# A change to a kernel

A Trainium2 kernel in raw Bass. Each change is traced through the code before it is run; then its result is given, and at the end why.

## The inputs

From the reference program:

~~~python
D_MODEL = 2048
BATCH = 1
SEQ = 256
DEPTH = 1
D_MIX = D_MODEL
HG_DK = 128
HG_DV = 128
HG_WIDTH = D_MIX // 2
HG_HEADS = HG_WIDTH // HG_DV
HG_QK = HG_HEADS * HG_DK
GDN_DK = 128
GDN_DV = 128
GDN_WIDTH = D_MIX - HG_WIDTH
GDN_HEADS = GDN_WIDTH // GDN_DV
GDN_QK = GDN_HEADS * GDN_DK
CONV_K = 4
CHUNK = 64
D_FF = 4 * D_MODEL
N_MOD = 6
EPS = 1e-6
HG_COLS = 2 * HG_QK + 2 * HG_WIDTH
GDN_CONV_CH = 2 * GDN_QK + GDN_WIDTH
GDN_COLS = GDN_CONV_CH + GDN_WIDTH + 2 * GDN_HEADS
IN_COLS = HG_COLS + GDN_COLS
MEM_LEN = 256
HEAD_DIM = 64
A_WIDTH = 3 * D_MODEL // 8
A_HEADS = A_WIDTH // HEAD_DIM
A_PATTERNS = ((128, 1), (512, 4), (2048, 16))
B_WIDTH = D_MODEL // 4
B_HEADS = B_WIDTH // HEAD_DIM
BLOCK_Q = 128
C_HEADS = 4
C_VW = 3 * D_MODEL // 8
C_DV = C_VW // C_HEADS
C_DK = C_DV // 2
C_KW = C_HEADS * C_DK
C_GATE_RANK = 16
C_GATE_TAU = 16.0
C_CHUNK = 64
MIX_WIDTH = A_WIDTH + B_WIDTH + C_VW
PROJ_WIDTH = sum(PROJ_SPLITS)
CROSS_HEADS = 4
CROSS_DH = 128
CONV_W = 3
def setup_inputs(seed=0):
    out = dict(first_inputs(seed))
    for name, value in second_inputs(seed + 1).items():
        if name != "x":
            out[name + "_2"] = value
    return out
def setup_inputs(seed=0):
    import zlib
    import numpy as np
    out = dict(_drawn_inputs(seed))
    spreads = {}
    factors = {'post_mix_norm': 2.737,
     'pre_ffn_norm': 2.821,
     'post_ffn_norm': 2.968,
     'hg_norm': 3.543,
     'gdn_norm': 4.416,
     'mem_norm_2': 7.797,
     'f_bias_2': 64.0,
     'c_gate_b_2': 4.271,
     'c_norm_2': 3.324,
     'norm_cross_2': 8.0,
     'conv_b_2': 36.177,
     'norm_ffn_2': 8.0}
    for name, (base, spread) in spreads.items():
        noise = np.random.default_rng([zlib.crc32(name.encode()), seed]).standard_normal(out[name].shape)
        drawn = base * np.exp(spread * noise) if base else spread * noise
        out[name] = __import__('jax').numpy.asarray(drawn.astype(out[name].dtype))
    for name, factor in factors.items():
        out[name] = (out[name] * factor).astype(out[name].dtype)
    return out
~~~

## The kernel

This version passes the check below. Parts that the changes do not touch are left out, as marked.

~~~python
import numpy as np
import concourse.bass as bass
from concourse import mybir
from contextlib import ExitStack
F32 = mybir.dt.float32
F32R = mybir.dt.float32r
U8 = mybir.dt.uint8
ALU = mybir.AluOpType
ACT = mybir.ActivationFunctionType
AX = mybir.AxisListType.X
ds = bass.ds
D, T = 2048, 256
KT = D // 128
TT = T // 128
CH = 128
H1, DH = 8, 128
GRP = H1 * DH
# ... lines 18 to 20 left out
AH, BH, HD = 12, 8, 64
# ... lines 22 to 27 left out
UW = 1024
RAWN, SPN = 4, 4
LEVELS = (1, 2, 4, 8, 16, 32, 64)
FAR = -1.0e30
NMASK = 2 * len(LEVELS) - 1
def mod_loads(row, kt, *positions):
    return {j: [(row, kt + n, 0)] for n, j in enumerate(positions)}
FILL_AFTER = 1
class Chunk:
    def __init__(self, w, row0, col0, kn, width, lhs, out, row_step=0, col_step=0, ada=None, phase=None, mid=0, pair=False,
                 fill=(), turned=None, mods=None, cont=False):
        self.w, self.row0, self.col0, self.kn, self.width = w, row0, col0, kn, width
        self.lhs, self.out, self.row_step, self.col_step = lhs, out, row_step, col_step
        self.ada, self.phase, self.mid = ada, phase, mid
        self.tiles = None
        self.fill = fill
        self.mod_sums, self.cont, self.between = mods or {}, cont, {}
# ... lines 45 to 58 left out
def number(segments, first_sums):
    u, n, done, signals = 0, len(first_sums), [3] * 4, [3, 3, 3, 0]
# ... lines 61 to 63 left out
    ada = 0
    for iters, chunks in segments:
        for i in range(iters):
            for c in chunks:
# ... lines 68 to 84 left out
                now["end"] = dict(u=u, done=list(done), banks=c.banks, width=c.width, half=c.half, out=c.out,
                                  col=c.out[2] + i * c.out[3])
# ... lines 87 to 109 left out
def shape_constants():
    a, b = np.arange(128)[:, None], np.arange(128)[None, :]
    f = np.stack([a == b, a >= 0 * b, a <= b, a > b], 1).astype(np.float32)
    neg_t = np.where(a <= b, 0.0, FAR).astype(np.float32)
# ... lines 114 to 120 stand in the diff
    bucket = np.where(d < 16, d, np.minimum(large, 31))
    count = (d <= 128).astype(int) + (d % 4 == 0) + (d % 16 == 0)
    oh = np.zeros((33, 384), np.float32)
    for j in range(384):
        if d[j] >= 0 and count[j] > 0:
            oh[bucket[j], j] = 1.0
# ... lines 127 to 133 stand in the diff
        def S(name):
            if name not in sems:
                sems[name] = ctx.enter_context(nc.semaphore(name))
            return sems[name]
        def psb(name, shape, dt=F32):
            return ctx.enter_context(nc.sbuf_tensor(name, shape, dt))
        def region(*parts):
            with ExitStack() as r:
                return [r.enter_context(nc.sbuf_tensor(*p)) for p in parts]
# ... lines 143 to 146 left out
        MOD = psb("modulation", [128, 4, D])
        CF = psb("tables", [128, 6, 128])
        CM = psb("masks", [128, NMASK, 128], U8)
        COLS = psb("columns", [128, 384])
        ROWS = psb("small_rows", [128, 496])
# ... lines 152 to 154 left out
        QK21 = QK21T[:, :]
# ... lines 156 to 158 left out
        THIN_T = psb("narrow_turned", [NARROW, T])
        psb("spacing", [128, 80])
# ... lines 161 to 169 stand in the diff
            ("lhs2_high", [128, KT, T], F32R), ("lhs2_low", [128, KT, T], F32R),
            ("x2_rows", [128, TT, D], F32), ("y_rows", [128, TT, D], F32),
            ("hid_high", [128, 8, T], F32R), ("hid_low", [128, 8, T], F32R), ("hid_rows", [128, TT, UW], F32),
            ("vec", [128, D], F32))
        _, _, _, P2 = region(("q0", [128, KT, T], F32R), ("q1", [128, KT, T], F32R), ("q2", [128, TT, D], F32),
                             ("proj2", [128, TT, INC2], F32))
        _, _, _, P2R = region(("r0", [128, KT, T], F32R), ("r1", [128, KT, T], F32R), ("r2", [128, TT, D], F32),
                              ("proj2_turned", [128, TT, INC2], F32R))
        _, _, _, _, MEM_HERE = region(("s0", [128, KT, T], F32R), ("s1", [128, KT, T], F32R), ("s2", [128, TT, D], F32),
                                      ("s3", [128, TT, D], F32), ("memory_here", [128, KT, T], F32))
        VALUES_KEPT = MEM_HERE[:, 0:2, :]
# ... lines 181 to 191 stand in the diff
            return Chunk(a[name], row0, col0, kn, width, lhs, outp, **kw)
        first = (LH, LL)
# ... lines 194 to 201 left out
        def in1(j, phase=None, ada=None, k0=0, kn=KT, add=False, mods=None, cont=False):
            return ck("w_in", 128 * k0, j * UW, kn, UW, [z[:, k0:k0 + kn, :] for z in first],
                      ("add" if add else "copy", P, j * UW, 0), phase=phase, ada=ada, mods=mods, cont=cont)
        def up1(c, step=0, phase=None, ada=None):
            return ck("w_ff1", 0, c * UW, KT, UW, second, ("relu", NAT, 0, 0), col_step=step * UW, phase=phase, ada=ada)
        def down1(c, step=0, phase=None, ada=(None, None), lhs=hid, second_half="none"):
            return [ck("w_ff2", c * UW, h * UW, 8, UW, lhs, ("add", Y, h * UW, 0), row_step=step * UW,
                       phase=phase if h == 0 else second_half, ada=ada[h]) for h in range(2)]
# ... lines 210 to 217 left out
        def down2(c, step=0, phase=None, lhs=hid, second_half="none"):
            kn = min(8, (DFF2 - c * UW) // 128)
            return [ck("w_down_2", c * UW, h * UW, kn, UW, lhs, ("add", X, h * UW, 0), row_step=step * UW,
                       phase=phase if h == 0 else second_half) for h in range(2)]
        MEM_KV = MOD[:, 2, :]
        MEM_ROWS = P[:, 0, 0:TT * D].rearrange("p (t d) -> p t d", t=TT)
        MEM_TURNED = P[:, 1, 0:KT * T].rearrange("p (k t) -> p k t", k=KT)
        MEM_SPARE = P[:, 1, 0:D]
# ... lines 226 to 241 stand in the diff
                     in1(K2, "conv_key_end", in_ada[5], k0=G2_AT, kn=G2_N, add=True),
# ... lines 243 to 249 stand in the diff
            "ffn1": [(1, [up1(0, phase="norm_ffn1", ada=mod_loads(3, 4, 3, 5, 6, 7))]), (1, [up1(1, phase="hid1_first", ada=mod_loads(3, 8, 0, 1, 2, 3))]),
                     (6, down1(0, 1, "hid_wait") + [up1(2, 1, "hid1")]),
                     (1, down1(6, phase="hid_wait", ada=(mod_loads(3, 12, 1, 3), mod_loads(3, 14, 1, 3)), second_half="hid1_tail")),
# ... lines 253 to 261 left out
        stages["ffn2"] += [(3, down2(0, 1, "hid_wait") + up2(2, 1, ("hid2_gates", "hid2_values"))),
                           (1, down2(3, phase="hid_wait") + up2(5, 0, ("hid2", None))),
# ... lines 264 to 270 stand in the diff
                  stages["ffn2"][-1][1][-1]):
            c.staggered = True
        for c in stages["cq"][0][1]:
# ... lines 274 to 292 left out
        for name, part in stages.items():
            if stop == "in" :
                break
            segs += part
            if name == {"mx": "mix2"}.get(stop, stop):
# ... lines 298 to 304 stand in the diff
        round_of, r = {}, 0
        for nm, k in (("norm_in", 8), ("conv1", 4), ("mem", 8), ("conv0", 4), ("conv2", 4), ("mix1", 8), ("norm_ffn1", 8), ("hid1", 28), ("hid1_last", 4), ("norm_in2", 8),
# ... lines 307 to 310 left out
        def sp_chunk(sp, c, i):
            n = c.at["n"]
            def load(dst, src, whole=True):
                nonlocal n
                if n >= RAWN:
                    kind, value = RELEASE[n - RAWN]
                    sp.wait_ge(S(dict(lo="low_made", ada="ada_used", mod="mod_summing", native="native_used")[kind]),
# ... lines 318 to 320 left out
            for k in range(0, c.kn, 2):
# ... lines 322 to 329 left out
                elif c.pair:
                    for j in range(m):
                        row = r0 + 128 * j
# ... lines 333 to 345 left out
                for x in range(c.ada_after(k // 2)):
# ... lines 347 to 350 left out
                    row, kt, _ = c.ada[k // 2][x]
                    x0 = (2 + row) * D
                    load(RAW[:, n % RAWN, :, :].rearrange("p j n -> p (j n)"), a["w_ada"][128 * kt:128 * kt + 128, x0:x0 + D])
        def first_load(n, q, kt, at=0):
            return mod_pair(RAW[:, n % RAWN, :, :].rearrange("p j n -> p (j n)")[:, at:], q, kt)
        def mod_pair(raw, q, kt):
            k0, nk = GROUPS[q]
            w = 128 * nk
            return (raw[:, 0:2 * w].rearrange("p (c n) -> p c n", c=2),
                    a["w_ada"][128 * kt:128 * kt + 128, 0:2 * D].rearrange("p (c n) -> p c n", c=2)[:, :, 128 * k0:128 * k0 + w])
# ... lines 361 to 370 left out
        def act_chunk(act, c, i, hooks, evac):
            for k in range(c.kn):
# ... lines 373 to 378 left out
                act.activation(WHI[:, u % SPN, 0:c.width], raw_unit(c, n, k),
                               ACT.Copy).then_inc(S("high_made"), 1)
# ... lines 381 to 383 left out
        def dve_chunk(dve, c, i, hooks, evac):
            for k in range(c.kn):
# ... lines 386 to 390 left out
                                  WHI[:, u % SPN, 0:c.width].bitcast(F32), ALU.subtract).then_inc(S("low_made"), 1)
                if c.ada and k % 2 == 1 and k // 2 in c.ada:
# ... lines 393 to 399 stand in the diff
                            dve.wait_ge(S(f"weights_in{m % RAWN}"), landed(m))
                            ada_step(dve, MOD[:, row, :], RAW[:, m % RAWN, :, :].rearrange("p j n -> p (j n)"), kt, done)
# ... lines 402 to 406 left out
        def mod_step(dve, q, kt, m, at=0):
            w = MOD_SUMS[q].shape[1]
# ... lines 409 to 418 stand in the diff
                ins = dve.tensor_scalar(acc, row, c, None, ALU.mult)
            else:
                dve.wait_ge(S("mod_summing"), done)
                ins = dve.scalar_tensor_tensor(out=acc, in0=row, scalar=c, in1=acc, op0=ALU.mult, op1=ALU.add)
            ins.then_inc(S("mod_summing"), 1)
# ... lines 424 to 505 left out
        def act_evac(act, c, i):
            for b, t, h, w, count, (sem, value), col in out_banks(c, i, ("copy", "relu", "scaled")):
# ... lines 508 to 514 left out
                if kind == "scaled":
                    act.activation(o, PS[:, b, 0:w], ACT.Copy, scale=rstd("ffn2_in", t)).then_inc(S(f"bank_free{b}"), 1)
                else:
                    act.activation(o, PS[:, b, 0:w], ACT.Relu if kind == "relu" else ACT.Copy).then_inc(
# ... lines 519 to 525 stand in the diff
                dve.wait_ge(sem, value)
                dve.wait_ge(S("squares_summed"), SQUARES_BEFORE["post_mix"] + b + 4 * (col // UW) + 1)
                dve.tensor_tensor(Y[:, t, col + 512 * h:col + 512 * h + w], PS[:, b, 0:w],
                                  MOD[:, 0, col + 512 * h:col + 512 * h + w], ALU.mult).then_inc(S(f"bank_free{b}"), 1)
            for b, t, h, w, count, (sem, value), col in out_banks(c, i, ("add",)):
# ... lines 531 to 549 left out
        def act_round(act, r, lh, kt0, nk, i=None, step=0):
            act.wait_ge(S("round_ready"), val(r + 1, step, i))
            act.activation(lh[:, kt0:kt0 + nk, :].rearrange("p k t -> p (k t)"), PS[:, 4 + r % 4, 0:nk * T],
                           ACT.Copy).then_inc(S("round_high"), 1)
# ... lines 554 to 580 left out
        def tile_waits(name, *steps):
            def wait(k):
                def f(pe):
                    pe.wait_ge(S("round_free"), round_of[name] + k // 2 + 1)
                return f
            fns = [wait(k) if k % 2 == 0 else None for k in range(KT)]
            for k, f in steps:
                fns[k] = both(f, fns[k]) if fns[k] else f
            return fns
# ... lines 590 to 595 left out
        class Chain:
            n = 0
            def __init__(self, eng):
                self.eng = eng
            def __call__(self, ins):
                Chain.n += 1
                ins.then_inc(S("vector_step"), 1)
                self.eng.wait_ge(S("vector_step"), Chain.n)
        NORMS = ["norm_in", "mem", "hg_heads", "gdn_heads", "post_mix", "pre_ffn", "post_ffn", "mix_in", "gla_heads",
                 "cross_in", "ffn2_in", "final"]
        NSQ = [n for n in NORMS if not n.endswith("heads")]
        JOINT = ("post_mix", "post_ffn", "cross_in", "ffn2_in", "final")
        SQUARES = dict(post_mix=8, pre_ffn=4, post_ffn=6, mix_in=4, cross_in=6, ffn2_in=6, final=6)
# ... lines 609 to 612 left out
        SQUARES_BEFORE = before(lambda n: SQUARES.get(n, TT) if n in NSQ else 0)
# ... lines 614 to 665 left out
        def row_vector(name, cols=D):
            return a[name].rearrange("(o n) -> o n", o=1).to_broadcast([128, cols])
# ... lines 668 to 674 left out
        def sp_first(sp):
            for n, (q, kt, rows) in enumerate(FIRST_LOADS):
# ... lines 677 to 680 left out
                if n == 1:
                    sp.dma_start(XN[:, :, :], a["x"].rearrange("(t p) d -> p t d", p=128)).then_inc(S("x_in"), 16)
# ... lines 683 to 689 left out
        def pool_start(pool):
# ... lines 691 to 706 left out
            pool.memset(MOD[:, 0:3, :], 0.0).then_inc(S("cleared"), 1)
            pool.wait_ge(S("cleared"), 1)
            pool.dma_start(MOD[0:1, 0:3, :].rearrange("o c d -> o (c d)"),
# ... lines 710 to 720 stand in the diff
            if x == 0:
# ... lines 722 to 734 stand in the diff
            pool_gate_row(pool, 3)
            pool.wait_ge(S("round_free"), round_of["mem"] + 8)
# ... lines 737 to 739 left out
        def act_memory_square(t):
            def f(act):
                act.wait_ge(S("mem_in"), 16)
                act.activation(MEM_SPARE, MEM_ROWS[:, t, :], ACT.Square, accum_out=rstd("mem", t)).then_inc(
                    S("squares_summed"), 1)
                act.wait_ge(S("squares_summed"), SQUARES_BEFORE["mem"] + t + 1)
            return f
        def act_memory_scale(t):
            def f(act):
                act.wait_ge(S("rstd_ready"), MEANS_BEFORE["mem"] + t + 1)
                act.activation(MEM_ROWS[:, t, :], MEM_ROWS[:, t, :], ACT.Copy, scale=rstd("mem", t)).then_inc(
                    S("rows_scaled"), 1)
            return f
        def dve_memory_means(dve):
            for t in range(TT):
                dve.wait_ge(S("squares_summed"), SQUARES_BEFORE["mem"] + t + 1)
                stat = rstd("mem", t)
                dve.tensor_scalar(stat, stat, 1.0 / D, EPS, ALU.mult, ALU.add).then_inc(S("mean_ready"), 1)
        def pe_memory_turn(j):
            def f(pe):
                if j == 0:
                    pe.wait_ge(S("rows_scaled"), 2 * TT)
                    pe.wait_ge(S("round_free"), round_of["mem"])
# ... lines 763 to 811 left out
        def act_memory_values(act, v):
            act.wait_ge(S("native_used"), NATIVE_DONE[1 + v])
            act.activation(VALUES_KEPT, PS[:, 6:8, 0:256], ACT.Copy).then_inc(S("native_copied"), 1)
# ... lines 815 to 819 left out
        ROW_VECTORS = [(0, "hg_norm", 128), (128, "gdn_norm", 128), (256, "gdn_a_log", 8), (264, "gdn_dt_bias", 8),
                       (272, "f_bias_2", 8), (296, "c_norm_2", CV)]
        def pe_first(pe):
            def piece(p):
                ci, last = p // 2, p == PIECES - 1
                pe.wait_ge(S(f"first_in{p % 4}"), 16 * (p // 4 + 1))
                for j in range(2):
                    k = 2 * (p % 2) + j
                    pe.wait_ge(S("h_made"), k + 1)
                    for h in range(2):
                        for t in range(TT):
                            b = 2 * h + t
                            if ci and k == 0:
                                pe.wait_ge(S(f"bank_free{b}"), ci)
                            mm = nc.tensor.matmul(PS[:, b, :], XTURN[:, k, 128 * t:128 * t + 128],
# ... lines 835 to 842 stand in the diff
            pe.wait_ge(S("pool_in0"), 9 * 16)
            for s, rows in enumerate((128, 112, 128)):
                nc.tensor.transpose(PS[:, s, 0:rows], STG[0:rows, s, :], CF[0:rows, 0, 0:rows]).then_inc(
# ... lines 846 to 861 left out
        def mod_columns(pe, q, first, count):
            k0, nk = GROUPS[q]
            pe.wait_ge(S("mod_summing"), KT * (q + 1))
            for n in range(first, first + count):
                comp, k = divmod(n, nk)
                x = 16 * comp + k0 + k
                mm = nc.tensor.matmul(PS[:, 7, x:x + 1], MOD_SUMS[q][:, 128 * n:128 * n + 128], ONES[:, 0:1], start=True, stop=True)
            if first + count == 2 * nk:
                mm.then_inc(S("mod_columns"), 1)
        def act_turned_input(act, q, first, count):
            act.wait_ge(S("mod_made"), q + 1)
            for k in range(first, first + count):
                act.activation(LH[:, k, :], XTURN[:, k, :], ACT.Identity, scale=SCALE_COL[:, k:k + 1],
                               bias=SHIFT_COL[:, k:k + 1])
                act.activation(XTURN[:, k, :], XTURN[:, k, :], ACT.Identity, scale=SCALE_COL[:, k:k + 1],
                               bias=SHIFT_COL[:, k:k + 1]).then_inc(S("h_made"), 1)
        def dve_mod_cols(dve, link, q):
            k0, nk = GROUPS[q]
            dve.wait_ge(S("mod_columns"), q + 1)
            cs = slice(k0, k0 + nk)
            link(dve.tensor_tensor(SCALE_COL[:, cs], PS[:, 7, 16 + k0:16 + k0 + nk], BIAS1[:, cs], ALU.add))
            dve.tensor_tensor(SHIFT_COL[:, cs], PS[:, 7, k0:k0 + nk], BIAS0[:, cs], ALU.add)
            dve.scalar_tensor_tensor(out=SCALE_COL[:, cs], in0=SCALE_COL[:, cs], scalar=1.0, in1=GAIN0[:, cs],
                                     op0=ALU.add, op1=ALU.mult).then_inc(S("mod_made"), 1)
        def dve_input_low(dve, first, count):
            for k in range(first, first + count):
                dve.wait_ge(S("h_made"), k + 1)
                dve.tensor_tensor(LL[:, k, :], XTURN[:, k, :], LH[:, k, :].bitcast(F32), ALU.subtract).then_inc(S("x_low"), 1)
# ... lines 890 to 924 left out
        def dve_first(dve):
            link = Chain(dve)
            dve.memset(STG[:, :, :], 0.0).then_inc(S("cleared_by_dve"), 1)
# ... lines 928 to 946 left out
            for n in range(KT // 2, len(FIRST_LOADS)):
                q, kt, _ = FIRST_LOADS[n]
# ... lines 949 to 953 left out
            link(dve.reciprocal(tmp, tmp))
# ... lines 955 to 963 stand in the diff
        class Lane:
# ... lines 965 to 1170 left out
        CN, QK_PAIR, XT, _ = Lb
# ... lines 1172 to 1226 left out
        def conv_at(fns, *places):
            for eng, make in (("pe", pe_conv), ("act", act_conv), ("dve", dve_conv)):
                hooks = fns.setdefault(eng, [])
                hooks += [None] * (max(at for at, _, _ in places) + 1 - len(hooks))
                for at, n, x in places:
                    hooks[at] = both(hooks[at], make(n, x)) if hooks[at] else make(n, x)
            return fns
# ... lines 1234 to 1367 left out
        def pe_mix1(pe):
# ... lines 1369 to 1410 left out
        def act_keys(act):
            act.wait_ge(S("native_used"), NATIVE_DONE[0])
            act.wait_ge(S("decay_keys"), HG.TOTAL["keys"])
            act.activation(KEYS_KEPT, bank_cols(2, 2), ACT.Copy).then_inc(S("native_copied"), 1)
# ... lines 1415 to 1426 left out
        def act_mix1(act):
# ... lines 1428 to 1438 left out
            act.activation(LB[:, 0, :], bank_cols(4, 4), ACT.Copy).then_inc(S("hg_queries"), 1)
            in_turn(ACT_PLAN, h=HG.act(act), g=act_delta(act), r=act_hg_rest(act),
                    k=act_keys(act))
# ... lines 1442 to 1448 stand in the diff
                m = MIX_LOAD + kt
                dve.wait_ge(S(f"weights_in{m % RAWN}"), landed(m))
                ada_step(dve, MOD[:, 2, :], RAW[:, m % RAWN, :, :].rearrange("p j n -> p (j n)"), kt, ADA_IN + kt)
# ... lines 1452 to 1461 left out
        def dve_gate_args(dve):
            link = Chain(dve)
# ... lines 1464 to 1470 stand in the diff
            dve.tensor_tensor(GATES[:, 2:4, :], GATES[:, 0:2, :], GATES[:, 8:10, :], ALU.max).then_inc(S("gate_args"), 1)
# ... lines 1472 to 1588 left out
        def pe_gdn_split(pe):
            pe_split(pe, "mix1", P, 8, ready=(S("mix1_ready"), 2), first=8, wait=False)
        def act_gdn_split(act):
# ... lines 1592 to 1614 left out
        def act_narrow_high(act, n, parts, w):
            act.wait_ge(S("narrow_in"), 16 * parts)
            act.activation(THIN_HI[:, :, 0:w], THIN[:, :, 0:w], ACT.Copy).then_inc(S("narrow_high_made"), 1)
        def dve_narrow_low(dve, n, w):
            dve.wait_ge(S("narrow_high_made"), n + 1)
            dve.tensor_tensor(THIN_LO[:, :, 0:w], THIN[:, :, 0:w], THIN_HI[:, :, 0:w].bitcast(F32),
                              ALU.subtract).then_inc(S("narrow_low_made"), 1)
        def pe_narrow(pe, n, lhs, w, rounds):
            pe.wait_ge(S("narrow_low_made"), n + 1)
            pe.wait_ge(S("round_free"), rounds)
            lh, ll = lhs
            o = PS[0:w, 4, 0:T]
            for k in range(KT):
                nc.tensor.matmul(o, THIN_HI[:, k, 0:w], lh[:, k, :], start=(k == 0), stop=False)
                nc.tensor.matmul(o, THIN_HI[:, k, 0:w], ll[:, k, :], start=False, stop=False)
                mm = nc.tensor.matmul(o, THIN_LO[:, k, 0:w], lh[:, k, :], start=False, stop=(k == KT - 1))
            mm.then_inc(S("narrow_ready"), 1)
        def act_narrow_copy(act, n, w):
            act.wait_ge(S("narrow_ready"), n + 1)
            act.activation(THIN_T[0:w, :], PS[0:w, 4, 0:T], ACT.Copy).then_inc(S("narrow_copied"), 1)
# ... lines 1635 to 1639 left out
        def dve_narrow_take(dve, n, dst, w, c0):
            dve.wait_ge(S("narrow_rows"), n + 1)
            dve.tensor_copy(dst, PS[:, 5, 0:TT * w].rearrange("p (t n) -> p t n", t=TT)[:, :, c0:w]).then_inc(
                S("narrow_taken"), 1)
        TAIL2 = INC2 - 8
        def in_gate():
            def low(k):
                return lambda pe: pe.wait_ge(S("x_low"), k + 1)
            def dve_first_low(dve):
                dve_mod_cols(dve, Chain(dve), 1)
                dve_input_low(dve, 4, 2)
# ... lines 1651 to 1670 stand in the diff
            return conv_at(dict(pe=[None] * 5 + [lambda pe: pe_narrow(pe, 0, first, NARROW1, round_of["conv1"] + 2)],
                                act=[None, None, act_memory_scale(0), act_memory_scale(1)],
                                dve=[dve_memory_means]), (1, 1, 2), (3, 1, 3))
# ... lines 1674 to 1680 stand in the diff
        def gdn_silu():
            return conv_at(dict(act=[None] * 4 + [act_silu(1, 0), act_silu(1, 1), act_silu(0, 0), act_silu(0, 1), None,
# ... lines 1683 to 1718 left out
        def pe_mod_sum(pe, row, steps, copied):
            pe.wait_ge(S("ada_used"), steps)
            if copied:
                pe.wait_ge(S("mod_copied"), copied)
            else:
                pe.wait_ge(S("round_free"), round_of["mix1"] + 8)
            for b in range(4):
                mm = nc.tensor.matmul(PS[:, 4 + b, :], ONES, MOD[:, row, 512 * b:512 * b + 512], start=True, stop=True)
            mm.then_inc(S("mod_summed"), 1)
# ... lines 1728 to 1760 left out
        def late_turn(name, part, first, nk):
            def f(pe):
                if first == 0:
                    pe.wait_ge(S("squares_summed"), SQUARES_BEFORE[NORM_OF[name]] + TT)
# ... lines 1765 to 1780 left out
        def late_mean(name):
            def f(dve):
                m = NORMS.index(name)
                stat = SM[:, 2 * m:2 * m + TT]
                dve.wait_ge(S("squares_summed"), SQUARES_BEFORE[name] + SQUARES[name])
                Chain(dve)(dve.tensor_reduce(stat, PARTS[name], AX, ALU.add))
                dve.tensor_scalar(stat, stat, 1.0 / D, EPS, ALU.mult, ALU.add).then_inc(S("mean_ready"), 1)
            return f
# ... lines 1789 to 1815 stand in the diff
            dve.memset(Y[:, :, :], 0.0).then_inc(S("cleared_by_dve"), 1)
            dve.wait_ge(S("cleared_by_dve"), 2)
        norm_ffn1 = norm_steps("norm_ffn1", lambda act: act_squares_pieces(act, "pre_ffn", X), residual_ffn1, MOD[:, 2, :],
# ... lines 1819 to 1839 left out
        for iters, chunks in segs:
            for c in chunks:
                if c.phase and c.phase not in ("none", "hid_wait"):
# ... lines 1843 to 1891 left out
            dve.tensor_tensor(MOD[:, 3, :], bank_cols(4, 4), VEC[:, :], ALU.mult).then_inc(S("mod_copied"), 1)
# ... lines 1893 to 1947 left out
        CSTAT = SM[:, 144:152]
        def pool_mix2(pool):
# ... lines 1950 to 1956 stand in the diff
                pool.dma_start(BIASA[:, h, :], src).then_inc(S("pool_in3"), 16)
# ... lines 1958 to 1962 left out
            pool.dma_start(CROSS_ROW, row_vector("norm_cross_2")).then_inc(S("vecs_in"), 16)
# ... lines 1964 to 1967 left out
        def pe_mix2(pe):
# ... lines 1969 to 1982 left out
            def score(h):
                bq, bk, q, p, _ = head_columns(h)
# ... lines 1985 to 2032 left out
            pe.wait_ge(S("distance_row"), AH)
# ... lines 2034 to 2044 left out
            pe.wait_ge(S("qk2_copied"), 2)
# ... lines 2046 to 2052 stand in the diff
            for r in range(3):
                out_turn(r)
# ... lines 2055 to 2225 left out
        def dve_mix2(dve):
# ... lines 2227 to 2264 left out
                    yield
            dve_narrow_low(dve, 1, NARROW)
# ... lines 2267 to 2273 stand in the diff
                out_low(r)
                yield
# ... lines 2276 to 2537 left out
        for phase, turns in (("hid2_gates", (0, 1)), ("hid2_values", (0, 1)), ("hid2", (4,))):
# ... lines 2539 to 2544 left out
        def hid2_step(value, q, at, nk, apart, last_q=3, hi=L2H, lw=L2L):
# ... lines 2546 to 2556 left out
            def low(dve, n, looped, i, q, nk):
                dve.wait_ge(S("hid_high2"), val(4 * n + q + 1, 4 if looped else 0, i))
                dve.tensor_tensor(lw[:, 2 * q:2 * q + nk, :], GT[:, 2 * q:2 * q + nk, :],
                                  hi[:, 2 * q:2 * q + nk, :].bitcast(F32), ALU.subtract).then_inc(S("hid_low2"), 1)
# ... lines 2561 to 2626 left out
        def wait_hidden(pe, c, i):
            if c.w is a["w_ff2"]:
# ... lines 2629 to 2644 stand in the diff
                  ("ffn1_tail", dict(pe=[None, pe_ffn1_tail], act=[None, None, act_ffn1_tail],
                                     dve=[None, dve_ffn1_gate, None, dve_ffn1_rows])),
# ... lines 2647 to 2698 left out
        def _(sp):
# ... lines 2700 to 2703 left out
        def _(act):
# ... lines 2705 to 2708 left out
        def _(dve):
# ... lines 2710 to 2713 left out
        def _(pe):
# ... lines 2715 to 2717 left out
        def _(pool):
# ... lines 2719 to 2742 left out
        add(name, array if name in _WHOLE else array[0])
# ... lines 2744 to 2755 left out
~~~

## The check

Each version is built for the chip and then run in the instruction-level simulator with its race detector on. The run must end, and the outputs must be finite and agree with the reference within bounds. A version can fail by a data race, a semaphore race, a deadlock, NaN or inf, wrong values, a read of memory that it has not written, or a refusal by the build. The simulator fills memory that was never written with NaN and refuses most reads of bytes that still belong to an earlier tile.

## Change 1, to the kernel above

~~~diff
--- before.py
+++ after.py
@@ -114,7 +114,7 @@
     neg = np.where(b <= a, 0.0, FAR).astype(np.float32)
     f = np.concatenate([f, neg_t[:, None], neg[:, None]], 1)
     lv = [(a // (2 * m) == b // (2 * m)) & (a % (2 * m) < m) & (b % (2 * m) >= m) for m in LEVELS]
-    u = np.stack([a == b] + lv + [x.T for x in lv[1:-1]], 1).astype(np.float32)
+    u = np.stack([a == b] + lv + [x.T for x in lv[1:-1]], 1)
     d = 255 - np.arange(384)
     e = np.maximum(d, 1).astype(np.float32)
     large = 16 + (np.log(e / 16) / np.log(2048 / 16) * 16).astype(np.int32)
@@ -127,7 +127,7 @@
             oh[32, j] = np.log(count[j])
         else:
             oh[32, j] = FAR
-    return f.reshape(128, -1), u.reshape(128, -1), oh
+    return f.reshape(128, -1), u.reshape(128, -1).astype(np.uint8), oh
 def block_pair(nc, a, out, stop=None):
     with ExitStack() as ctx:
         sems = {}
@@ -161,9 +161,10 @@
         IDENT, ONES, UPPER, AFTER, NEG_T, CAUSAL = (CF[:, j, :] for j in range(6))
         LT = [("lhs_high", [128, KT, T], F32R), ("lhs_low", [128, KT, T], F32R)]
         LH, LL, P = region(*LT, ("proj", [128, TT, INC], F32))
-        _, _, XN, _, STG, MASK_ROWS = region(
+        _, _, XN, _, STG = region(
             *[(f"n1_{n}", s, d) for n, s, d in LT], ("x_rows", [128, TT, D], F32), ("half_row", [128, INC - 2 * D], F32),
-            ("column_rows", [128, 3, 128], F32), ("mask_rows", [128, NMASK * 128], F32))
+            ("column_rows", [128, 3, 128], F32))
+        _, SUMS1 = region(("y0", [128, 10, T], F32), ("second_sums", [128, 6 * T], F32))
         _, XTURN = region(("z0", [128, KT, T], F32R), ("x_turned", [128, KT, T], F32))
         (LB,) = region(("scratch", [128, 4, TT * GRP], F32))
         LH2, LL2, X, Y, L2H, L2L, NAT, VEC = region(
@@ -181,11 +182,11 @@
         PS = ctx.enter_context(nc.psum_tensor("banks", [128, 8, 512], F32))
         NARROW1 = 2 * H1
         GROUPS = [(0, 4), (4, 6), (10, 6)]
-        MOD_SUMS = [QK21, MOD[:, 3, 0:1536], MOD[:, 3, 0:1536]]
+        MOD_SUMS = [QK21, SUMS1[:, :], MOD[:, 3, 0:1536]]
         FIRST_LOADS = [(0, 2 * j, 2) for j in range(KT // 2)] + [(1, kt, 1) for kt in range(KT)]
         FIRST_CHUNKS = (5, 4, 6, 7)
         OWN_ROW = MOD[:, 3, :]
-        LAST_MODS = [P[:, 0, 0:D], P[:, 0, D:2 * D], P[:, 1, D:2 * D]]
+        LAST_MODS = [P[:, t, D * n:D * n + D] for t in range(TT) for n in range(2)]
         PIECES = 2 * len(FIRST_CHUNKS)
         FIRST_AFTER = {6: 0, 7: 1, 9: 2, 12: 3, 15: 4, 17: 5, 19: 6, 21: 7}
         def ck(name, row0, col0, kn, width, lhs, outp, **kw):
@@ -226,16 +227,16 @@
         KEY_FILL = [("keys", x) for x in range(KT // 2)]
         VALUE_FILL = [[(f"values{v}", x) for x in range(KT // 8)] for v in range(2)]
         in_ada, in_mods, kt = [], [], 0
-        for x in ((), (), (), (4,), (1,), (1,), (0, 1, 2), (1, 4, 7), (1, 2, 4, 5, 6, 7), (0, 1, 2, 3, 5, 6, 7), (0, 1, 2, 4, 5, 6)):
+        for x in ((), (), (), (4,), (0, 2), (1,), (0, 1, 2), (1, 3, 5, 7), (1, 2, 3, 5, 6, 7), (0, 1, 2, 3, 5, 6, 7), range(8)):
             done = sum(len(y) for y in in_ada)
             in_ada.append({p: [(*divmod(done + n, KT), (done + n) % 2)] for n, p in enumerate(x)})
-        for units in ((2, 3, 4, 5), (0, 1, 3, 4, 5), (0, 1, 4, 5), (0, 1, 2)):
+        for units in ((1, 2, 3, 4, 5), (0, 1, 3, 4, 5), (0, 1, 4, 5), (0, 1)):
             in_mods.append({k: kt + n for n, k in enumerate(units)})
             kt += len(units)
         K0, K1, K2 = FIRST_CHUNKS[0:3]
         (G1_AT, G1_N), (G2_AT, G2_N) = GROUPS[1:3]
         segs = [(1, [in1(FIRST_CHUNKS[3], "in_gate", k0=G1_AT, kn=G1_N, mods=in_mods[0], cont=True),
-                     in1(K2, "in_value", k0=G1_AT, kn=G1_N, add=True, mods=in_mods[1]),
+                     in1(K2, None, k0=G1_AT, kn=G1_N, add=True, mods=in_mods[1]),
                      in1(K1, None, k0=G1_AT, kn=G1_N, add=True, mods=in_mods[2]),
                      in1(K0, "in_key", in_ada[3], k0=G1_AT, kn=G1_N + G2_N, add=True, mods=in_mods[3]),
                      in1(K1, "conv_key", in_ada[4], k0=G2_AT, kn=G2_N, add=True),
@@ -243,7 +244,7 @@
                      in1(FIRST_CHUNKS[3], "in_memory", in_ada[6], k0=G2_AT, kn=G2_N, add=True)] +
                  [in1(j, ("conv_rest", "gdn_silu", "gdn_norms", "in1_last")[j], in_ada[7 + j]) for j in range(4)])]
         segs[0][1][0].lag = segs[0][1][0].act_lag = 1
-        segs[0][1][3].between = {(3, 2): (0, 3), (3, 3): (3, 3), (4, 0): (6, 3), (4, 1): (9, 3)}
+        segs[0][1][3].between = {(3, b): (3 * b, 3) for b in range(4)}
         in_segs = len(segs)
         stages = {
             "mix1": [(1, whole("w_out", "post", Y, D, hooks0="mix1"))],
@@ -264,7 +265,6 @@
                            (1, down2(4, phase="hid_wait", second_half="hid2_tail")),
                            (1, down2(5, phase="hid2_last", lhs=second))]
         stages["ffn1"][-1][1][1].phase = "ffn1_tail"
-        stages["mix1"][0][1][1].phase = "mix1_end"
         stages["co"][0][1][1].phase = "co_tail"
         stages["mix2"][0][1][-1].phase = "mix2_tail"
         for c in (stages["mix1"][0][1][-1], stages["ffn1"][-1][1][-1], stages["mix2"][0][1][-1], stages["co"][0][1][-1],
@@ -298,7 +298,6 @@
                 break
         if stop != "in":
             segs[in_segs][1][0].mid = KT
-            segs[in_segs][1][0].ada = mod_loads(1, 12, 3, 4, 5, 6)
             segs[in_segs][1][1].ada = mod_loads(3, 0, 1, 3, 5, 7)
         RELEASE, TAIL = number(segs, [KT * q + kt + n for q, kt, n in FIRST_LOADS])
         OWN_ADA = [(row, kt, KT * row + kt + 1) for c in segs[0][1] for j in range(KT // 2) for row, kt, own in c.ada_at(j) if own]
@@ -393,7 +392,7 @@
                     for row, kt, own in c.ada[k // 2]:
                         done = c.at["ada"] + c.mid * (k // 2 > 1) + sum(len(c.ada_at(y)) for y in range(k // 2))
                         if own:
-                            dve.wait_ge(S("pool_in3"), 16 * (OWN_ADA.index((row, kt, done + 1)) + 1))
+                            dve.wait_ge(S("pool_in4"), 16 * (len(ROW_VECTORS) + OWN_ADA.index((row, kt, done + 1)) + 1))
                             ada_step(dve, MOD[:, row, :], OWN_ROW, kt, done)
                         else:
                             m = n + 1
@@ -409,10 +408,8 @@
             dve.wait_ge(S(f"weights_in{m % RAWN}"), landed(m))
             mod_sum(dve, q, kt, RAW[:, m % RAWN, :, :].rearrange("p j n -> p (j n)")[:, at:at + w])
         def last_mod_step(dve, kt):
-            if kt == 0:
-                dve.wait_ge(S("mod_columns"), 2)
-            dve.wait_ge(S(f"pool_in{kt % 3}"), 144 * (kt % 3 == 0) + 16 * (kt // 3 + 1))
-            mod_sum(dve, 2, kt, LAST_MODS[kt % 3][:, 0:MOD_SUMS[2].shape[1]])
+            dve.wait_ge(S(f"pool_in{kt % 4}"), 144 * (kt % 4 == 0) + 16 * (kt // 4 + 1))
+            mod_sum(dve, 2, kt, LAST_MODS[kt % 4][:, 0:MOD_SUMS[2].shape[1]])
         def mod_sum(dve, q, kt, row):
             acc, c, done = MOD_SUMS[q], COND[:, kt:kt + 1], KT * q + kt
             if kt == 0:
@@ -519,7 +516,7 @@
                         S(f"bank_free{b}"), 1)
             for b, t, h, w, count, (sem, value), col in out_banks(c, i, ("post",)):
                 act.wait_ge(sem, value)
-                act.wait_ge(S("mod_copied"), 2 + col // UW)
+                act.wait_ge(S("mod_copied"), 3)
                 act_square(act, "post_mix", b + 4 * (col // UW), PS[:, b, 0:w], PARTS["post_mix"][:, t, col // 512 + h:col // 512 + h + 1])
         def dve_evac(dve, c, i):
             for b, t, h, w, count, (sem, value), col in out_banks(c, i, ("post",)):
@@ -710,11 +707,11 @@
                            a["b_ada"][2 * D:5 * D].rearrange("(o n) -> o n", o=1)).then_inc(S("masks_in"), 16)
             pool.wait_ge(S("round_ready"), 8)
             for kt in range(KT):
-                pool.wait_ge(S("mod_summing"), 2 * KT - 4 if kt < 3 else 2 * KT + kt - 2)
-                pool.dma_start(*mod_pair(LAST_MODS[kt % 3], 2, kt)).then_inc(S(f"pool_in{kt % 3}"), 16)
-                if kt == 2:
-                    pool.dma_start(MASK_ROWS[:, :], a["table_m"]).then_inc(S("masks_in"), 16)
-                if kt == 4:
+                pool.wait_ge(S("mod_summing"), 2 * KT - 4 if kt < 4 else 2 * KT + kt - 3)
+                pool.dma_start(*mod_pair(LAST_MODS[kt % 4], 2, kt)).then_inc(S(f"pool_in{kt % 4}"), 16)
+                if kt == 5:
+                    pool.dma_start(CM[:, :, :].rearrange("p j n -> p (j n)"), a["table_m"]).then_inc(S("masks_in"), 16)
+                if kt == 7:
                     pool_narrow_in(pool, 0, ((0, a["w_in"][:, 8 * GRP:8 * GRP + NARROW1]),))
         def pool_gate_row(pool, x):
             row, kt, _ = OWN_ADA[x]
@@ -722,13 +719,13 @@
                 pool.wait_ge(S("mod_columns"), 3)
             else:
                 pool.wait_ge(S("ada_used"), OWN_ADA[x - 1][2])
-            pool.dma_start(OWN_ROW, a["w_ada"][128 * kt:128 * kt + 128, (2 + row) * D:(3 + row) * D]).then_inc(S("pool_in3"), 16)
+            pool.dma_start(OWN_ROW, a["w_ada"][128 * kt:128 * kt + 128, (2 + row) * D:(3 + row) * D]).then_inc(S("pool_in4"), 16)
         def pool_memory(pool):
             pool.wait_ge(S("mod_summing"), 3 * KT)
             pool.dma_start(MEM_ROWS, a["mem_2"].rearrange("(t p) d -> p t d", p=128)).then_inc(S("mem_in"), 16)
+            for k0, name, n in ROW_VECTORS:
+                pool.dma_start(ROWS[:, k0:k0 + n], row_vector(name, n)).then_inc(S("pool_in4"), 16)
             pool_gate_row(pool, 0)
-            for k0, name, n in ROW_VECTORS:
-                pool.dma_start(ROWS[:, k0:k0 + n], row_vector(name, n)).then_inc(S("rows_in"), 16)
             pool_gate_row(pool, 1)
             pool_rstd(pool, "mem")
             pool_gate_row(pool, 2)
@@ -835,8 +832,8 @@
                                                   first_piece(p)[:, j, 512 * h:512 * h + 512], start=(k == 0), stop=(k == 3 and ci < 3))
                             if k == 3 and b < 3 and ci < 3:
                                 mm.then_inc(S(f"bank_done{b}"), 1)
-                            if last and j == 0:
-                                mod_columns(pe, 1, 3 * b, 3)
+                            if last and 2 <= 4 * j + b < 6:
+                                mod_columns(pe, 1, 3 * (4 * j + b - 2), 3)
                 mm.then_inc(S("native_used"), 1)
             pe.wait_ge(S("tables_in"), 32)
             nc.tensor.transpose(PS[:, 7, 0:16], COND_ROWS, CF[0:16, 0, 0:16]).then_inc(S("columns_ready"), 1)
@@ -955,9 +952,6 @@
             link(dve.tensor_tensor(l0, l0, tmp, ALU.mult))
             link(dve.tensor_scalar(l1, l0, -1.0, 1.0, ALU.mult, ALU.add))
             link(dve.tensor_scalar(SM[:, 168:176], l0, 1.0, None, ALU.subtract))
-        def act_masks(act):
-            act.wait_ge(S("masks_in"), 32)
-            act.activation(CM[:, :, :].rearrange("p j n -> p (j n)"), MASK_ROWS[:, :], ACT.Copy)
         def straight(program):
             for _ in program:
                 pass
@@ -1442,7 +1436,7 @@
             act_split(act, "mix1", LH2, 8)
         EPS_COL, ONE_COL, DEPS_COL = SM[:, 236:237], SM[:, 237:238], SM[:, 239:240]
         MIX1 = next(c for _, cs in segs for c in cs if c.phase == "mix1")
-        ADA_IN = 28
+        ADA_IN = 2 * KT
         MIX_LOAD = MIX1.fill_load(len(KEY_FILL))
         def ada_mix(dve, first, count):
             for kt in range(first, first + count):
@@ -1464,7 +1458,7 @@
             dve.memset(EPS_COL, EPS)
             dve.memset(DEPS_COL, DH * EPS)
             link(dve.memset(ONE_COL, 1.0))
-            dve.wait_ge(S("rows_in"), 16 * len(ROW_VECTORS))
+            dve.wait_ge(S("pool_in4"), 16 * len(ROW_VECTORS))
             dve.tensor_tensor(g3[0], P[:, :, 8 * GRP:8 * GRP + H1], on_heads(264), ALU.add)
             link(dve.tensor_scalar(g3[1], P[:, :, 8 * GRP + H1:8 * GRP + 2 * H1], -1.0, None, ALU.mult))
             link(dve.tensor_scalar(GATES[:, 8:10, :], GATES[:, 0:2, :], -1.0, None, ALU.mult))
@@ -1651,20 +1645,16 @@
             return dict(pe=[low(k) for k in range(6)],
                         act=[lambda act: act_turned_input(act, 1, 4, 3), lambda act: act_turned_input(act, 1, 7, 3)],
                         dve=[dve_first_low, lambda dve: dve_input_low(dve, 6, 2), lambda dve: dve_input_low(dve, 8, 2)])
-        def in_value():
-            def dve_low(dve):
-                dve.wait_ge(S("h_high"), 4)
-                dve_input_low(dve, 0, 4)
-            return dict(act=[None, act_masks], dve=[None, dve_low])
+        def dve_first_lows(dve):
+            dve.wait_ge(S("h_high"), 4)
+            dve_input_low(dve, 0, 4)
         def in_key():
             def low(k):
                 return lambda pe: pe.wait_ge(S("x_low"), 10 + k + 1)
-            return dict(pe=[None] * 4 + [None, None] + [low(k) for k in range(6)],
-                        act=[None, lambda act: act_narrow_high(act, 0, 1, NARROW1)] + [None] * 3 +
-                        [lambda act: act_turned_input(act, 2, 10, 6)],
-                        dve=[None, lambda dve: dve_narrow_low(dve, 0, NARROW1)] + [None] * 2 +
-                        [lambda dve: dve_mod_cols(dve, Chain(dve), 2)] +
-                        [lambda dve, k=k: dve_input_low(dve, k, 2) for k in (10, 12, 14)])
+            return dict(pe=[None] * 6 + [low(k) for k in range(6)],
+                        act=[None] * 4 + [lambda act: act_turned_input(act, 2, 10, 6), None, lambda act: act_narrow_high(act, 0, 1, NARROW1)],
+                        dve=[None] * 3 + [lambda dve: dve_mod_cols(dve, Chain(dve), 2)] +
+                        [lambda dve, k=k: dve_input_low(dve, k, 2) for k in (10, 12, 14)] + [lambda dve: dve_narrow_low(dve, 0, NARROW1)])
         def conv_key():
             return conv_at(dict(act=[act_memory_square(0), None, act_memory_square(1)]), (1, 1, 0), (3, 1, 1))
         def conv_key_end():
@@ -1674,7 +1664,7 @@
         def in_memory():
             return dict(pe=[lambda pe: pe_narrow_turn(pe, 0, NARROW1), None] + [pe_memory_pair(j) for j in range(4)],
                         act=[lambda act: act_narrow_copy(act, 0, NARROW1), None, act_memory_pair(0), act_memory_pair(1)],
-                        dve=[None, lambda dve: dve_narrow_take(dve, 0, P[:, :, 8 * GRP:8 * GRP + NARROW1], NARROW1, 0)])
+                        dve=[dve_first_lows, lambda dve: dve_narrow_take(dve, 0, P[:, :, 8 * GRP:8 * GRP + NARROW1], NARROW1, 0)])
         def conv_rest():
             return conv_at(dict(act=[act_memory_pair(2), act_memory_pair(3)] + [None] * 10 + [act_memory_kept]), (3, 0, 0), (5, 0, 1), (7, 0, 2), (9, 0, 3),
                            (11, 2, 0), (13, 2, 1))
@@ -1789,27 +1779,25 @@
         H_BEFORE = dict(norm_ffn1=0, norm_in2=3, norm_cross=6, norm_ffn2=9)
         NORM_OF = dict(norm_ffn1="pre_ffn", norm_in2="mix_in", norm_cross="cross_in", norm_ffn2="ffn2_in")
         def pe_mod2(pe):
-            pe_mod_sum(pe, 2, ADA_IN + KT, 1)
+            pe_mod_sum(pe, 2, ADA_IN + KT, 2)
         def pe_mod0(pe):
             pe_mod_sum(pe, 0, KT, 0)
         def pe_mod1(pe):
-            pe.wait_ge(S("squares_summed"), SQUARES_BEFORE["post_mix"] + 4)
-            pe_mod_sum(pe, 1, 3 * KT, 2)
+            pe_mod_sum(pe, 1, ADA_IN, 1)
         def dve_mod0(dve):
             dve.wait_ge(S("vecs_in"), 32)
             dve.wait_ge(S("mod_summed"), 1)
             dve.tensor_tensor(MOD[:, 0, :], bank_cols(4, 4), VEC[:, :], ALU.mult).then_inc(S("mod_copied"), 1)
         def act_mod1(act):
-            act.wait_ge(S("mod_summed"), 3)
+            act.wait_ge(S("mod_summed"), 2)
             act.activation(MOD[:, 1, :], bank_cols(4, 4), ACT.Copy).then_inc(S("mod_copied"), 1)
         def dve_mod2(dve):
-            dve.wait_ge(S("mod_summed"), 2)
+            dve.wait_ge(S("mod_summed"), 3)
             dve.wait_ge(S("masks_in"), 48)
             dve.scalar_tensor_tensor(out=MOD[:, 2, :], in0=bank_cols(4, 4), scalar=1.0, in1=VEC2, op0=ALU.add,
                                      op1=ALU.mult).then_inc(S("mod_copied"), 1)
         def residual_ffn1(dve, link):
-            dve.wait_ge(S("pool_in1"), 80 + 16)
-            dve.wait_ge(S("mod_copied"), 3)
+            dve.wait_ge(S("pool_in1"), 64 + 16)
             dve_residual(dve, link, "post_mix", Y)
         def clear_y(dve):
             dve.wait_ge(S("round_free"), round_of["norm_ffn1"] + 8)
@@ -1950,7 +1938,7 @@
             for h in range(AH):
                 pool.wait_ge(S("distance_row"), h + 1)
                 pool.dma_start(a["toeplitz"][h, :, :], TOE[:, h, :]).then_inc(S("pool_in2"), 16)
-            pool.wait_ge(S("pool_in2"), 80 + 16 * AH)
+            pool.wait_ge(S("pool_in2"), 64 + 16 * AH)
             for h in range(AH):
                 flat = a["toeplitz"][h, :, :].rearrange("p x -> (p x)")
                 src = flat[127:127 + 128 * 383].rearrange("(p x) -> p x", x=383)[:, 0:256]
@@ -2046,7 +2034,7 @@
             qk_turn(5)
             yield 37
             pe.wait_ge(S("qk2_copied"), 6)
-            pe.wait_ge(S("pool_in3"), 16 * (len(OWN_ADA) + AH))
+            pe.wait_ge(S("pool_in3"), 64 + 16 * AH)
             yield from attention(0, AH)
             yield 54
             pe.wait_ge(S("heads_out"), AH)
@@ -2267,7 +2255,7 @@
             yield 12
             dve_narrow_take(dve, 1, P2[:, :, TAIL2:TAIL2 + 8], NARROW, 16)
             yield 37
-            dve.wait_ge(S("pool_in3"), 16 * (len(OWN_ADA) + AH))
+            dve.wait_ge(S("pool_in3"), 64 + 16 * AH)
             yield from attention(0, AH)
             yield 54
             for r in range(3):
@@ -2629,16 +2617,15 @@
                 wait_hid(pe, c, i)
             else:
                 pe.wait_ge(S("hid_low2"), val(LOWS_BEFORE[id(c)], 4 if i is not None else 0, i))
-        phases = [("in_gate", in_gate()), ("in_value", in_value()), ("in_key", in_key()), ("conv_key", conv_key()),
+        phases = [("in_gate", in_gate()), ("in_key", in_key()), ("conv_key", conv_key()),
                   ("conv_key_end", conv_key_end()), ("in_memory", in_memory()), ("conv_rest", conv_rest()), ("gdn_silu", gdn_silu()),
                   ("gdn_norms", dict(pe=[None] + [pe_norm_sums(n, half) for n in range(2) for half in range(2)] + [None, pe_gate_sums],
                                      act=[None] * 5 + [act_norm_logs, act_norm_roots], dve=[dve_gates] + [None] * 6 + [dve_gate_sums])),
                   ("in1_last", dict(pe=[pe_values] + [None] * 9 + [pe_in1_last], dve=[dve_values(0), dve_values(1)])),
-                  ("mix1", dict(pe=tile_waits("mix1", (0, pe_mix1), (7, pe_gdn_split), (9, pe_mod0), (12, pe_mod2)),
-                                act=[None, act_mix1] + [None] * 4 + [act_gdn_split],
+                  ("mix1", dict(pe=tile_waits("mix1", (0, pe_mix1), (7, pe_gdn_split), (9, pe_mod0), (11, pe_mod1), (13, pe_mod2)),
+                                act=[None, act_mix1] + [None] * 4 + [act_gdn_split] + [None] * 4 + [act_mod1],
                                 dve=[None, dve_mix1, dve_gdn_scale, dve_gdn_gate] + [None] * 2 + [dve_gdn_split] + [None] * 2 +
-                                [dve_mod0] + [None] * 2 + [dve_mod2])),
-                  ("mix1_end", dict(pe=[None] * 3 + [pe_mod1], act=[None] * 3 + [act_mod1])),
+                                [dve_mod0] + [None] * 3 + [dve_mod2])),
                   ("norm_ffn1", norm_ffn1),
                   ("hid1", hid1_fns(4)), ("hid1_first", {eng: [None] * 3 + fns + ([None] * 2 + [lambda dve, c, i: clear_y(dve)] if eng == "dve" else []) for eng, fns in hid1_fns(4).items()}), ("hid_wait", dict(pe=[wait_hidden])), ("hid1_tail", last_hid1()),
                   ("hid1_last", dict(pe=[pe_hid1_made])),
~~~

### Trace

1. Hunks in order.
- `table_m` becomes uint8 on the host. `MASK_ROWS` goes and the `SUMS1` view (`second_sums`) comes.
- `MOD_SUMS[1]` moves to `SUMS1`. `LAST_MODS` has four slots in `P`.
- `in_ada`, `in_mods`, `between` and the K2 phase (`in_value` becomes None) change. The `mix1_end` phase and the `mod_loads(1, 12, ...)` loads go.
- Own-row waits use `pool_in4`. `last_mod_step` uses `pool_in{kt % 4}` and drops its `mod_columns` wait. The post evacuation waits `mod_copied` 3.
- Pool start, gate rows and memory change: masks go straight to `CM`, row vectors signal `pool_in4`.
- PE `mod_columns(1)` is placed differently. `act_masks` goes. `ADA_IN = 2 * KT`. `rows_in` goes.
- `in_value` goes. `dve_first_lows` is made and hooked in `in_memory`. The `in_key` hooks move.
- `pe_mod1` and `pe_mod2` swap order. The `residual_ffn1`, `pool_in1`, `pool_in2` and `pool_in3` constants change, and so does the phases table.

2. Masks. `CM` is U8 and the DMA now sends `table_m` into it on Pool. A dtype difference would also be legal there, since the Trainium skill's DMA page puts casting DMAs on GpSimd. The shape is 13*128 on both sides. The removed `act_masks` held the only printed `masks_in` 32 wait. Who orders the `CM` readers now? The readers and the first `ada_step` lines are left out, so this stays open.

3. `LAST_MODS`. XN is 4096 floats and `half_row` is INC-4096, so `column_rows` (STG) starts at `P[:, 1, 0]`. New slot 2, `P[:, 1, 0:D]`, therefore covers STG (384 floats) and the old `MASK_ROWS`. Could the kt=2 load overwrite STG before PE transposes it? Pool first waits `round_ready` 8 and `mod_summing` 28. The STG transposes stand near the front of `pe_first`, but the place of the rounds is left out, so nothing printed fails here. Slot reuse: kt=4 waits 2*16+4-3 = 33, which is the count after step 32 (kt=0). kt=15 waits 44, after kt=11. That closes.

4. DMA counts. `pool_in1` gets kt 1, 5, 9, 13 = 64, and the new wait is 64+16. `pool_in2` gets 2, 6, 10, 14 = 64, then 64+16*AH. `pool_in3` gets 3, 7, 11, 15 = 64, then AH bias loads. `pool_in0` waits 144+16 at kt=0 and 144+64 at kt=12. Each agrees.

5. `pool_in4`. Six row vectors give 96, and gate row 0 makes 112. Could the wait for 96 in `dve_gate_args` be met by row 0's partial increments? Own rows are the odd steps, and step 1 falls in `in_ada[4]` (`conv_key`). There DVE waits 16*(6+0+1) = 112, which needs all seven DMAs. Gate row 1 waits `ada_used` 2, so no later increment can mix in. If `dve_gate_args` follows `conv_key` on DVE, as its use of the narrow projection suggests, the 96 is already covered.

6. `SUMS1`. y0 takes 10*T floats, so `second_sums` lies on `LH[:, 10:16, :]`. ACT writes those in `act_turned_input(2, 10, 6)` after `mod_made` 3, hence after `mod_columns` 3. PE issues that after `mod_columns(1)`, and the PE page has matmuls complete in program order. The overlap is ordered. Dropping the `mod_columns` 2 wait is sound, because groups 1 and 2 no longer share `MOD[:, 3, 0:1536]`.

7. Schedules. `in_ada` lengths are 1+2+1+3+4+6+7+8 = 32 = `ADA_IN`. `in_mods` lengths are 5+5+4+2 = 16. `between` gives first = 0, 3, 6, 9 with three each, so 12 = 2*6. The new PE condition `2 <= 4*j + b < 6` gives indices 2 to 5, first = 0, 3, 6, 9, again 12. All close.

8. `x_low`. `dve_input_low` adds one per k. Before: `in_gate` did (4,2), (6,2), (8,2) = 6, `in_value` did (0,4) for 10, and `in_key` did 10, 12, 14 for 16. PE in `in_key` waits `pe.wait_ge(S("x_low"), 10 + k + 1)`, that is 11 to 16 at units 6 to 11, and the context line keeps the 10. Now the four increments of `dve_first_lows` sit in `in_memory()`, at DVE hook 0. What is the count during `in_key`? After `in_gate` it is 6. After the (10, 12, 14) hooks it is 12. `low(0)` and `low(1)` need 11 and 12 and are met. `low(2)` at unit 8 needs 13.

9. Could anything else supply the 13th increment? K2 has phase None and no hook, and K1 has none either. `in_gate` is printed in full, and its `dve_first_low` adds to `x_low` only by `dve_input_low(dve, 4, 2)`. Had `dve_first` already added some, the old waits 10+k+1 would have been loose by that number; the old total of exactly 6+4+6 = 16 matches them. The remaining source is `in_memory`, three chunks later.

10. Can DVE reach `in_memory` while PE stands at unit 8 of `in_key`? `in_key` is an `add` chunk with 12 units. Its banks are evacuated on DVE; `dve_evac` loops over `out_banks(..., ("add",))`, and the printed part of that function waits on `(sem, value)`. The add part itself is left out, but adding a bank must follow PE's last matmul into it. That evacuation precedes the `in_memory` hook. `WHI[:, u % SPN, ...]` with SPN = 4 also holds ACT and DVE: the unit four after 8 needs PE to release unit 8's slot. So DVE waits on PE unit 8 or later, and PE waits on DVE's later hook. The cycle is closed on every schedule.

11. A second fault lies behind it. `pe_narrow(pe, 0, first, ...)` is hooked at `conv_key_end`, unit 5, and reads `ll[:, k, :]` for k from 0. XTURN occupies LL's place, so for k 0..3 it would read the unsplit x before `in_memory` subtracts LH. The simulator would refuse that read, since those bytes still belong to XTURN, but it is never reached.

12. `mod_copied`. mod0 gives 1, mod1 2, mod2 3. `pe_mod1` waits 1 and `pe_mod2` waits 2. `act_mod1` waits `mod_summed` 2 and `dve_mod2` waits 3. `act_mod1` is at ACT hook 11, matching PE's 11, and `dve_mod2` is at DVE hook 13. The post evacuation waits 3. `residual_ffn1` drops its wait of 3, but DVE's own post evacuation needs `squares_summed`, which ACT issues after 3. That closes.

13. Ranking. The `x_low` cycle comes first and is certain: PE at unit 8 of `in_key` needs 13, while DVE can give only 12 before it needs PE. The early narrow read comes later, and the mask ordering is open. The forecast is a hang.

Verdict before the run: it deadlocks (chance of passing: 5 in 100).

### Result

The version deadlocked.

~~~text
DeadlockException: Deadlock detected!
simulate(): machine quiescent with 8 timeline(s) still parked — deadlock:
  Core 0: DVE waits for ACT, ACT waits for PE, PE waits for DVE.
  The program has branches, so an instruction said to be still to come may never run.
  Core 0: DVE is stuck at I-4453 (TensorTensor, kernel.py:389): high_made (Sem135) is 30 and must be >= 31. ACT I-1314 (Activation, kernel.py:378) would add 1, but ACT is stuck at it; 527 more instructions would add to it.
  Core 0: ACT is stuck at I-1314 (Activation, kernel.py:378): unit_used (Sem136) is 26 and must be >= 27. PE I-8358 (Matmult, kernel.py:443) would add 1, but comes 12 instructions after I-8346, where PE is stuck; 531 more instructions would add to it.
  Core 0: PE is stuck at I-8346 (EventSemaphore, just before kernel.py:441): x_low (Sem210) is 12 and must be >= 13. DVE I-4560 (TensorTensor, kernel.py:886) would add 1, but comes 62 instructions after I-4453, where DVE is stuck; 3 more instructions would add to it.
  Core 0: SP is stuck at I-158 (DMACopy, kernel.py:318): low_made (Sem111) is 30 and must be >= 32. DVE I-4453 (TensorTensor, kernel.py:389) would add 1, but DVE is stuck at it; 527 more instructions would add to it.
  Core 0: PL is stuck at I-17898 (DMACopy, kernel.py:722): ada_used (Sem112) is 1 and must be >= 2. DVE I-4458 (TensorScalarPtr, kernel.py:424) would add 1, but comes 3 instructions after I-4453, where DVE is stuck; 62 more instructions would add to it.
~~~

## Trying a fix

Steps 8 to 10 found it: PE is stuck at x_low 12, needing 13, while DVE waits for high_made 31 and ACT for unit_used 27. The four missing increments belong to dve_first_lows, which has to run before unit 8 of in_key and before pe_narrow.

~~~diff
--- before.py
+++ after.py
@@ -1654,5 +1654,5 @@
             return dict(pe=[None] * 6 + [low(k) for k in range(6)],
                         act=[None] * 4 + [lambda act: act_turned_input(act, 2, 10, 6), None, lambda act: act_narrow_high(act, 0, 1, NARROW1)],
-                        dve=[None] * 3 + [lambda dve: dve_mod_cols(dve, Chain(dve), 2)] +
+                        dve=[dve_first_lows] + [None] * 2 + [lambda dve: dve_mod_cols(dve, Chain(dve), 2)] +
                         [lambda dve, k=k: dve_input_low(dve, k, 2) for k in (10, 12, 14)] + [lambda dve: dve_narrow_low(dve, 0, NARROW1)])
         def conv_key():
@@ -1665,5 +1665,5 @@
             return dict(pe=[lambda pe: pe_narrow_turn(pe, 0, NARROW1), None] + [pe_memory_pair(j) for j in range(4)],
                         act=[lambda act: act_narrow_copy(act, 0, NARROW1), None, act_memory_pair(0), act_memory_pair(1)],
-                        dve=[dve_first_lows, lambda dve: dve_narrow_take(dve, 0, P[:, :, 8 * GRP:8 * GRP + NARROW1], NARROW1, 0)])
+                        dve=[None, lambda dve: dve_narrow_take(dve, 0, P[:, :, 8 * GRP:8 * GRP + NARROW1], NARROW1, 0)])
         def conv_rest():
             return conv_at(dict(act=[act_memory_pair(2), act_memory_pair(3)] + [None] * 10 + [act_memory_kept]), (3, 0, 0), (5, 0, 1), (7, 0, 2), (9, 0, 3),
~~~

The counts become 6, 10 and 16, so waits 11 to 16 name tiles 10 to 15 again. The low parts of tiles 0 to 3 now precede dve_narrow_low on DVE, whose signal orders pe_narrow after them, which also mends step 11. The later hook overwrites XTURN only after the early reads. The main risk is a fault hidden behind the hang, above all the CM mask ordering, which step 2 left open. Chance of passing: 88 in 100.

The patched version passed the check.

The pass confirms the new place of `dve_first_lows`; the patched version was not run on a chip. The patch cures the fault and gives up only the later split in `in_memory`. The cause's "has to run before unit 8 of in_key" is too strong: that holds while the `10` in `low` stays, and the data of tiles 0 to 3 is first needed by `pe_narrow`. That `dve_first_lows` overwrites `XTURN` only after the early reads rests on waits in left-out lines; the printed evidence for it is that the race detector found nothing in the patched version. No run tested the mask hunk alone.

## Why change 1 failed

The deciding rule comes from the code: a wait may count only increments that can come before it.

Before change 1 the `in_value` hook gave tiles 0 to 3 their four increments ahead of `in_key`. That placed them before the waits with the constant 10 and before the narrow read as well.

A chip would hang too, since these are the kernel's own semaphores and the increment sits behind the wait.

The trace in hindsight. The trace's verdict was right, by the real cause. Step 8 decided it, and step 10's `WHI` slot argument matches the message.

Step 10's evacuation route rests on a left-out part; the message shows the `WHI` route.

Step 11's early narrow read was never run.

Step 2's mask doubt stayed open in the first run, which ended early. The patched version passed without a new `masks_in` wait, so the `CM` readers are ordered after the DMA by something other than a `masks_in` 32 wait.

To carry over. When a block that increments a counting semaphore moves to a later phase, recount every wait between its old and new place, including constants in unchanged lines, and check every read of the data it used to make in time.
